# Scheduling of head-preparation steps around the pipelined attention loop on the tensor, scalar and vector engines

A Trainium2 kernel in raw Bass, reviewed for correctness before it was run.

## The reference

~~~python
import jax, jax.numpy as jnp
from jax import lax
import numpy as np
D_MODEL = 1024
BATCH = 1
SEQ = 512
DEPTH = 2
DEC_BATCH = 1
DEC_SEQ = 64
PAST_LEN = 256
CHUNK = 64
MLA_HEADS = 8
MLA_Q_RANK = 384
MLA_KV_RANK = 256
MLA_NOPE = 64
MLA_ROPE = 32
MLA_V = 64
MLA_SCALE = (MLA_NOPE + MLA_ROPE) ** -0.5
RET_HEADS = 4
RET_DK = 64
RET_DV = 128
BAND_HEADS = 8
BAND_HD = 64
BAND_PREV_CHUNKS = 8
BAND_WINDOW = BAND_PREV_CHUNKS * CHUNK
MAX_REL = 128
MEM_LEN = 256
MEM_HEADS = 4
MEM_HD = 128
D_FF = 4 * D_MODEL
N_BRANCH = 3
ROPE_THETA = 10000.0
EPS = 1e-6
Q_BLOCK = 128
NEG_INF = -1e30
IN_SIZES = (MLA_Q_RANK, MLA_KV_RANK, MLA_ROPE,
            RET_HEADS * RET_DK, RET_HEADS * RET_DK, RET_HEADS * RET_DV, RET_HEADS * RET_DV,
            BAND_HEADS * BAND_HD, BAND_HEADS * BAND_HD, BAND_HEADS * BAND_HD,
            N_BRANCH * D_MODEL)
IN_WIDTH = sum(IN_SIZES)
kernel_name = 'hybrid_mla_retention_band_stream_step'
def rms_norm(x, g):
    xf = x.astype(jnp.float32)
    y = xf * lax.rsqrt(jnp.mean(xf * xf, axis=-1, keepdims=True) + EPS)
    return (y * g.astype(jnp.float32)).astype(x.dtype)
def rope(x, pos):
    half = x.shape[-1] // 2
    inv = ROPE_THETA ** (-jnp.arange(half, dtype=jnp.float32) / half)
    ang = pos.astype(jnp.float32)[:, None] * inv[None, :]
    cos, sin = jnp.cos(ang)[:, None, :], jnp.sin(ang)[:, None, :]
    xf = x.astype(jnp.float32)
    x1, x2 = xf[..., :half], xf[..., half:]
    return jnp.concatenate([x1 * cos - x2 * sin, x2 * cos + x1 * sin], axis=-1).astype(x.dtype)
def split_cols(z):
    parts, start = [], 0
    for n in IN_SIZES:
        parts.append(z[..., start:start + n])
        start += n
    return parts
def mla_core(q_nope, q_pe, k_nope, k_pe, v, mask):
    s = (jnp.einsum('bqhd,bkhd->bhqk', q_nope, k_nope)
         + jnp.einsum('bqhd,bkd->bhqk', q_pe, k_pe)).astype(jnp.float32) * MLA_SCALE
    if mask is not None:
        s = jnp.where(mask, s, NEG_INF)
    p = jax.nn.softmax(s, axis=-1).astype(v.dtype)
    return jnp.einsum('bhqk,bkhd->bqhd', p, v)
def mla_prompt(q_nope, q_pe, k_nope, k_pe, v):
    B, S, H, _ = q_nope.shape
    nb = S // Q_BLOCK
    blocks = lambda t: t.reshape(B, nb, Q_BLOCK, H, t.shape[-1]).swapaxes(0, 1)
    k_chunk = jnp.arange(S) // CHUNK
    def one_block(args):
        i, qn, qp = args
        q_chunk = (i * Q_BLOCK + jnp.arange(Q_BLOCK)) // CHUNK
        return mla_core(qn, qp, k_nope, k_pe, v, k_chunk[None, :] <= q_chunk[:, None])
    o = lax.map(one_block, (jnp.arange(nb), blocks(q_nope), blocks(q_pe)))
    return o.swapaxes(0, 1).reshape(B, S, H, v.shape[-1])
def ret_log_decay():
    return jnp.log1p(-jnp.exp2(-5.0 - jnp.arange(RET_HEADS, dtype=jnp.float32)))
def retention_chunk(q, k, v, state, log_g):
    L = q.shape[1]
    idx = jnp.arange(L, dtype=jnp.float32)
    diff = idx[:, None] - idx[None, :]
    decay = jnp.where(diff >= 0, jnp.exp(log_g[:, None, None] * jnp.maximum(diff, 0.0)), 0.0)
    s = jnp.einsum('blhd,bmhd->bhlm', q, k) * decay[None]
    inner = jnp.einsum('bhlm,bmhe->blhe', s, v)
    cross = jnp.einsum('blhd,bhde->blhe', q, state) * jnp.exp(log_g[None, :] * (idx[:, None] + 1.0))[None, :, :, None]
    w = jnp.exp(log_g[None, :] * (L - 1.0 - idx[:, None]))
    new_state = state * jnp.exp(log_g * L)[None, :, None, None] + jnp.einsum('blhd,blhe,lh->bhde', k, v, w)
    return inner + cross, new_state
def retention_prompt(q, k, v, log_g):
    B, S, H, dk = q.shape
    nC = S // CHUNK
    to_chunks = lambda t: t.reshape(B, nC, CHUNK, H, t.shape[-1]).swapaxes(0, 1)
    def step(state, xs):
        qc, kc, vc = xs
        o, state = retention_chunk(qc, kc, vc, state, log_g)
        return state, o
    s0 = jnp.zeros((B, H, dk, v.shape[-1]), jnp.float32)
    state, o = lax.scan(step, s0, (to_chunks(q), to_chunks(k), to_chunks(v)))
    return o.swapaxes(0, 1).reshape(B, S, H, v.shape[-1]), state
def head_group_norm(o, g):
    mu = jnp.mean(o, axis=-1, keepdims=True)
    var = jnp.mean(jnp.square(o - mu), axis=-1, keepdims=True)
    y = (o - mu) * lax.rsqrt(var + EPS)
    return y.reshape(o.shape[0], o.shape[1], -1) * g.astype(jnp.float32)
def rel_bias(table, rel):
    return table[:, jnp.clip(rel, -MAX_REL, MAX_REL) + MAX_REL].astype(jnp.float32)
def band_core(q, k, v, bias, valid):
    s = jnp.einsum('bqhd,bkhd->bhqk', q, k).astype(jnp.float32) * (BAND_HD ** -0.5) + bias[None]
    if valid is not None:
        s = jnp.where(valid, s, NEG_INF)
    p = jax.nn.softmax(s, axis=-1).astype(v.dtype)
    return jnp.einsum('bhqk,bkhd->bqhd', p, v)
def band_prompt(q, k, v, table):
    B, S, H, D = q.shape
    nC = S // CHUNK
    span = BAND_WINDOW + CHUNK
    pad = ((0, 0), (BAND_WINDOW, 0), (0, 0), (0, 0))
    kp, vp = jnp.pad(k, pad), jnp.pad(v, pad)
    j = jnp.arange(span)
    bias = rel_bias(table, BAND_WINDOW + jnp.arange(CHUNK)[:, None] - j[None, :])
    qc = q.reshape(B, nC, CHUNK, H, D).swapaxes(0, 1)
    def one_chunk(args):
        c, qb = args
        kb = lax.dynamic_slice_in_dim(kp, c * CHUNK, span, axis=1)
        vb = lax.dynamic_slice_in_dim(vp, c * CHUNK, span, axis=1)
        valid = c * CHUNK - BAND_WINDOW + j >= 0
        return band_core(qb, kb, vb, bias, valid)
    o = lax.map(one_chunk, (jnp.arange(nC), qc))
    return o.swapaxes(0, 1).reshape(B, S, H, D)
def band_sample(q, k, v, cache_k, cache_v, table):
    L, W = q.shape[1], cache_k.shape[1]
    kpos = jnp.concatenate([jnp.arange(W) - W, jnp.arange(L)])
    bias = rel_bias(table, jnp.arange(L)[:, None] - kpos[None, :])
    return band_core(q, jnp.concatenate([cache_k, k], axis=1), jnp.concatenate([cache_v, v], axis=1), bias, None)
def memory_kv(mem, g, w_k, w_v):
    m = rms_norm(mem, g)
    return jnp.einsum('bmd,dhe->bmhe', m, w_k), jnp.einsum('bmd,dhe->bmhe', m, w_v)
def memory_attend(u, mk, mv, w_q, w_o):
    q = jnp.einsum('bsd,dhe->bshe', u, w_q)
    s = jnp.einsum('bshe,bmhe->bhsm', q, mk).astype(jnp.float32) * (MEM_HD ** -0.5)
    p = jax.nn.softmax(s, axis=-1).astype(mv.dtype)
    o = jnp.einsum('bhsm,bmhe->bshe', p, mv)
    return jnp.einsum('bshe,hed->bsd', o, w_o)
def trunk_layer(x, pos, l, P, mem_k, mem_v, past):
    B, S, _ = x.shape
    u = rms_norm(x, P['g_pre_mix'][l])
    z = jnp.einsum('bsd,de->bse', u, P['w_in'][l])
    zq, zkv, zpe, rq, rk, rv, rg, cq, ck, cv, zg = split_cols(z)
    heads = lambda t, h: t.reshape(B, S, h, -1)
    q_a = jnp.einsum('bsr,rhd->bshd', rms_norm(zq, P['g_mla_q'][l]), P['w_mla_uq'][l])
    q_nope, q_pe = q_a[..., :MLA_NOPE], rope(q_a[..., MLA_NOPE:], pos)
    ckv = rms_norm(zkv, P['g_mla_kv'][l])
    kpe = rope(zpe[:, :, None, :], pos)[:, :, 0, :]
    q_b = rope(heads(rq, RET_HEADS), pos).astype(jnp.float32)
    k_b = rope(heads(rk, RET_HEADS), pos).astype(jnp.float32) * (RET_DK ** -0.5)
    v_b = heads(rv, RET_HEADS).astype(jnp.float32)
    log_g = ret_log_decay()
    q_c, k_c, v_c = heads(cq, BAND_HEADS), heads(ck, BAND_HEADS), heads(cv, BAND_HEADS)
    table = P['band_rel_bias'][l]
    if past is None:
        ckv_all, kpe_all = ckv, kpe
    else:
        c_ckv, c_kpe, s_ret, c_bk, c_bv = past
        ckv_all = jnp.concatenate([c_ckv, ckv], axis=1)
        kpe_all = jnp.concatenate([c_kpe, kpe], axis=1)
    kv = jnp.einsum('bkr,rhd->bkhd', ckv_all, P['w_mla_ukv'][l])
    k_nope, v_a = kv[..., :MLA_NOPE], kv[..., MLA_NOPE:]
    if past is None:
        o_a = mla_prompt(q_nope, q_pe, k_nope, kpe_all, v_a)
        o_b, ret_state = retention_prompt(q_b, k_b, v_b, log_g)
        o_c = band_prompt(q_c, k_c, v_c, table)
        new = (ckv, kpe, ret_state.astype(x.dtype), k_c[:, -BAND_WINDOW:], v_c[:, -BAND_WINDOW:])
    else:
        o_a = mla_core(q_nope, q_pe, k_nope, kpe_all, v_a, None)
        o_b, ret_state = retention_chunk(q_b, k_b, v_b, s_ret.astype(jnp.float32), log_g)
        o_c = band_sample(q_c, k_c, v_c, c_bk, c_bv, table)
        new = (ckv, kpe, ret_state.astype(s_ret.dtype), k_c, v_c)
    y_b = (head_group_norm(o_b, P['g_ret_gn'][l]) * jax.nn.silu(rg.astype(jnp.float32))).astype(x.dtype)
    br_a = jnp.einsum('bse,ed->bsd', o_a.reshape(B, S, -1), P['w_br_a'][l])
    br_b = jnp.einsum('bse,ed->bsd', y_b, P['w_br_b'][l])
    br_c = jnp.einsum('bse,ed->bsd', o_c.reshape(B, S, -1), P['w_br_c'][l])
    gates = jax.nn.sigmoid((zg + P['b_gate'][l]).astype(jnp.float32)).astype(x.dtype)
    gates = gates.reshape(B, S, N_BRANCH, D_MODEL)
    merged = gates[:, :, 0] * br_a + gates[:, :, 1] * br_b + gates[:, :, 2] * br_c
    x = x + rms_norm(jnp.einsum('bsd,de->bse', merged, P['w_out'][l]), P['g_post_mix'][l])
    u = rms_norm(x, P['g_pre_mem'][l])
    x = x + rms_norm(memory_attend(u, mem_k, mem_v, P['w_mem_q'][l], P['w_mem_o'][l]), P['g_post_mem'][l])
    u = rms_norm(x, P['g_pre_ff'][l])
    h = jnp.square(jax.nn.relu(jnp.einsum('bsd,df->bsf', u, P['w_up'][l])))
    x = x + rms_norm(jnp.einsum('bsf,fd->bsd', h, P['w_down'][l]), P['g_post_ff'][l])
    return x, new
def setup_inputs(seed: int = 0) -> dict:
    key = jax.random.key(seed)
    ks = iter(jax.random.split(key, 40))
    nrm = lambda shape, scale: jax.random.normal(next(ks), shape, jnp.float32) * scale
    gain = lambda shape: 1.0 + nrm(shape, 0.05)
    bw = min(BAND_WINDOW, PAST_LEN)
    return {
        'x_prompt': nrm((BATCH, SEQ, D_MODEL), 1.0),
        'x_sample': nrm((DEC_BATCH, DEC_SEQ, D_MODEL), 1.0),
        'cache_mla_ckv': nrm((DEPTH, DEC_BATCH, PAST_LEN, MLA_KV_RANK), 1.0),
        'cache_mla_kpe': nrm((DEPTH, DEC_BATCH, PAST_LEN, MLA_ROPE), 1.0),
        'state_ret': nrm((DEPTH, DEC_BATCH, RET_HEADS, RET_DK, RET_DV), 1.0),
        'cache_band_k': nrm((DEPTH, DEC_BATCH, bw, BAND_HEADS, BAND_HD), 1.0),
        'cache_band_v': nrm((DEPTH, DEC_BATCH, bw, BAND_HEADS, BAND_HD), 1.0),
        'cache_mem_k': nrm((DEPTH, DEC_BATCH, MEM_LEN, MEM_HEADS, MEM_HD), 1.0),
        'cache_mem_v': nrm((DEPTH, DEC_BATCH, MEM_LEN, MEM_HEADS, MEM_HD), 1.0),
        'mem_prompt': nrm((BATCH, MEM_LEN, D_MODEL), 1.0),
        'g_pre_mix': gain((DEPTH, D_MODEL)),
        'w_in': nrm((DEPTH, D_MODEL, IN_WIDTH), D_MODEL ** -0.5),
        'g_mla_q': gain((DEPTH, MLA_Q_RANK)),
        'w_mla_uq': nrm((DEPTH, MLA_Q_RANK, MLA_HEADS, MLA_NOPE + MLA_ROPE), MLA_Q_RANK ** -0.5),
        'g_mla_kv': gain((DEPTH, MLA_KV_RANK)),
        'w_mla_ukv': nrm((DEPTH, MLA_KV_RANK, MLA_HEADS, MLA_NOPE + MLA_V), MLA_KV_RANK ** -0.5),
        'g_ret_gn': gain((DEPTH, RET_HEADS * RET_DV)),
        'band_rel_bias': nrm((DEPTH, BAND_HEADS, 2 * MAX_REL + 1), 0.2),
        'w_br_a': nrm((DEPTH, MLA_HEADS * MLA_V, D_MODEL), (MLA_HEADS * MLA_V) ** -0.5),
        'w_br_b': nrm((DEPTH, RET_HEADS * RET_DV, D_MODEL), (RET_HEADS * RET_DV) ** -0.5),
        'w_br_c': nrm((DEPTH, BAND_HEADS * BAND_HD, D_MODEL), (BAND_HEADS * BAND_HD) ** -0.5),
        'b_gate': nrm((DEPTH, N_BRANCH * D_MODEL), 0.02),
        'w_out': nrm((DEPTH, D_MODEL, D_MODEL), D_MODEL ** -0.5),
        'g_post_mix': gain((DEPTH, D_MODEL)),
        'g_pre_mem': gain((DEPTH, D_MODEL)),
        'g_mem': gain((DEPTH, D_MODEL)),
        'w_mem_q': nrm((DEPTH, D_MODEL, MEM_HEADS, MEM_HD), D_MODEL ** -0.5),
        'w_mem_k': nrm((DEPTH, D_MODEL, MEM_HEADS, MEM_HD), D_MODEL ** -0.5),
        'w_mem_v': nrm((DEPTH, D_MODEL, MEM_HEADS, MEM_HD), D_MODEL ** -0.5),
        'w_mem_o': nrm((DEPTH, MEM_HEADS, MEM_HD, D_MODEL), (MEM_HEADS * MEM_HD) ** -0.5),
        'g_post_mem': gain((DEPTH, D_MODEL)),
        'g_pre_ff': gain((DEPTH, D_MODEL)),
        'w_up': nrm((DEPTH, D_MODEL, D_FF), D_MODEL ** -0.5),
        'w_down': nrm((DEPTH, D_FF, D_MODEL), D_FF ** -0.5),
        'g_post_ff': gain((DEPTH, D_MODEL)),
    }
def reference(x_prompt, x_sample, cache_mla_ckv, cache_mla_kpe, state_ret, cache_band_k, cache_band_v,
              cache_mem_k, cache_mem_v, mem_prompt, g_pre_mix, w_in, g_mla_q, w_mla_uq, g_mla_kv, w_mla_ukv,
              g_ret_gn, band_rel_bias, w_br_a, w_br_b, w_br_c, b_gate, w_out, g_post_mix, g_pre_mem, g_mem,
              w_mem_q, w_mem_k, w_mem_v, w_mem_o, g_post_mem, g_pre_ff, w_up, w_down, g_post_ff):
    P = dict(g_pre_mix=g_pre_mix, w_in=w_in, g_mla_q=g_mla_q, w_mla_uq=w_mla_uq, g_mla_kv=g_mla_kv,
             w_mla_ukv=w_mla_ukv, g_ret_gn=g_ret_gn, band_rel_bias=band_rel_bias, w_br_a=w_br_a,
             w_br_b=w_br_b, w_br_c=w_br_c, b_gate=b_gate, w_out=w_out, g_post_mix=g_post_mix,
             g_pre_mem=g_pre_mem, w_mem_q=w_mem_q, w_mem_o=w_mem_o, g_post_mem=g_post_mem,
             g_pre_ff=g_pre_ff, w_up=w_up, w_down=w_down, g_post_ff=g_post_ff)
    pos_p = jnp.arange(x_prompt.shape[1])
    pos_s = cache_mla_ckv.shape[2] + jnp.arange(x_sample.shape[1])
    xp, xs = x_prompt, x_sample
    new_p = [[] for _ in range(7)]
    new_s = [[] for _ in range(5)]
    for l in range(DEPTH):
        mk, mv = memory_kv(mem_prompt, g_mem[l], w_mem_k[l], w_mem_v[l])
        xp, st_p = trunk_layer(xp, pos_p, l, P, mk, mv, None)
        xs, st_s = trunk_layer(xs, pos_s, l, P, cache_mem_k[l], cache_mem_v[l],
                               (cache_mla_ckv[l], cache_mla_kpe[l], state_ret[l], cache_band_k[l], cache_band_v[l]))
        for acc, t in zip(new_p, st_p + (mk, mv)):
            acc.append(t)
        for acc, t in zip(new_s, st_s):
            acc.append(t)
    stack = lambda ts: jnp.stack(ts, axis=0)
    return (xp, xs,
            stack(new_p[0]), stack(new_p[1]), stack(new_p[2]), stack(new_p[3]), stack(new_p[4]),
            stack(new_p[5]), stack(new_p[6]),
            stack(new_s[0]), stack(new_s[1]), stack(new_s[2]), stack(new_s[3]), stack(new_s[4]))
_drawn_inputs = setup_inputs
def setup_inputs(seed=0):
    import zlib
    import numpy as np
    out = dict(_drawn_inputs(seed))
    spreads = {}
    factors = {'g_mla_q': 6.287, 'b_gate': 7.125}
    for name, (base, spread) in spreads.items():
        noise = np.random.default_rng([zlib.crc32(name.encode()), seed]).standard_normal(out[name].shape)
        drawn = base * np.exp(spread * noise) if base else spread * noise
        out[name] = __import__('jax').numpy.asarray(drawn.astype(out[name].dtype))
    for name, factor in factors.items():
        out[name] = (out[name] * factor).astype(out[name].dtype)
    return out
~~~

## The kernel before

This version deadlocked:

~~~text
DeadlockException: Deadlock detected!
simulate(): machine quiescent with 21 timeline(s) still parked — deadlock:
  core 0 I-11116: parked on SemWait { wait: SyncWait { sync_type: semaphore, id: 118, ant_name: Some("out_done"), wait_mode: sem_ge_reg, wait_value: None, wait_reg: Some("DVE_tmp_11100") }, receive_overhead_ns: 7 }
  core 0 I-11117: parked on DeviceAcquire { device: Engine { engine: DVE, component: WAIT_STAGE }, role: OTHER, parts: DeviceParts { mask: 65535, mode: 0 } }
  core 0 I-14194: parked on SemWait { wait: SyncWait { sync_type: semaphore, id: 131, ant_name: Some("phase_done"), wait_mode: sem_ge_reg, wait_value: None, wait_reg: Some("SP_tmp_14191") }, receive_overhead_ns: 0 }
  core 0 I-616: parked on DeviceAcquire { device: Engine { engine: PE, component: WAIT_STAGE }, role: OTHER, parts: DeviceParts { mask: 65535, mode: 0 } }
  core 0 I-616: parked on SemWait { wait: SyncWait { sync_type: semaphore, id: 105, ant_name: Some("job_free"), wait_mode: sem_ge_reg, wait_value: None, wait_reg: Some("PE_tmp_613") }, receive_overhead_ns: 29 }
  core 0 I-617: parked on DeviceAcquire { device: Engine { engine: PE, component: WAIT_STAGE }, role: OTHER, parts: DeviceParts { mask: 65535, mode: 0 } }
  core 0 I-618: parked on DeviceAcquire { device: Engine { engine: PE, component: WAIT_STAGE }, role: OTHER, parts: DeviceParts { mask: 65535, mode: 0 } }
[cut]
~~~

Parts that the change does not touch are left out, as marked.

~~~python
from contextlib import ExitStack
import numpy as np
import concourse.bass as bass
from concourse import mybir
F32 = mybir.dt.float32
F32R = mybir.dt.float32r
ALU = mybir.AluOpType
ACT = mybir.ActivationFunctionType
AX_X = mybir.AxisListType.X
P = 128
DEPTH = 2
D = 1024
SEQ, DEC, PAST, MEM = 512, 64, 256, 256
NT = SEQ + DEC
HALF = NT // 2
KEYS = NT + PAST
KT = D // P
MLA_HEADS, NOPE, ROPE, MLA_V = 8, 64, 32, 64
QK = NOPE + ROPE
QR, CR = 384 // P, 256 // P
RET_HEADS, RET_DK, RET_DV = 4, 64, 128
BAND_HEADS, BAND_HD = 8, 64
MEM_HEADS, MEM_HD = 4, 128
FF = 4 * D
FF_CHUNKS = FF // D
OT = 512 // P
CHUNK = 64
EPS = 1e-6
NEG = -1e30
U_MLA_IN = QR + CR + 1
U_BRANCH = KT + KT // 2
U_RET = 2 * (2 + 2 * 2)
U_BAND = 4 * 3
U_MEM = MEM_HEADS * 3
U_FF = 2 * FF // P
_UNITS = U_MLA_IN + MLA_HEADS + 3 * U_BRANCH + U_RET + U_BAND + KT + U_MEM + KT // 2 + U_FF
UNITS = (_UNITS + 3) // 4 * 4
SPARE = UNITS - _UNITS
RING, RAW = 4, 2
LEAD = RING
GAINS = {}
_c = 0
for _n, _w in (("pre_mix", KT), ("post_mix", KT), ("pre_mem", KT), ("mem", KT), ("post_mem", KT),
               ("pre_ff", KT), ("post_ff", KT), ("mla_q", QR), ("mla_kv", CR), ("ret_gn", RET_HEADS),
               ("b_gate", 3 * KT)):
    GAINS[_n] = _c
    _c += _w
NGAIN = _c
CONST = {}
_c = 0
for _n, _w in (("ident", P), ("ones", P), ("rot_ret", P), ("rot_pe", P), ("first", P), ("neg", P),
               ("cross", 2 * P), ("decay", RET_HEADS * P), ("w_prompt", RET_HEADS), ("w_sample", RET_HEADS),
               ("g_prompt", 2), ("g_sample", 2)):
    CONST[_n] = _c
    _c += _w
NCONST = _c
Q_TILES = [(i * P, P, [(0, (i + 1) * P)], [(j * P, P, j) for j in range(i + 1)]) for i in range(SEQ // P)]
Q_TILES.append((SEQ, DEC, [(NT, PAST), (SEQ, DEC)], [(0, P, 4), (P, P, 5), (2 * P, DEC, 6)]))
MEM_TILES = [(i * P, P, [(0, MEM)], [(0, P, 0), (P, P, 1)]) for i in range(SEQ // P)]
MEM_TILES.append((SEQ, DEC, [(MEM, MEM)], [(0, P, 2), (P, P, 3)]))
NQ = len(Q_TILES)
V_TOKENS = [(i * P, P, i) for i in range(SEQ // P)]
ITEMS = (MLA_HEADS + BAND_HEADS + MEM_HEADS) * NQ
I_BAND = MLA_HEADS * NQ
I_MEM = I_BAND + BAND_HEADS * NQ
def plan(groups, per_group, offsets):
    at = {}
    for g in range(1, groups):
        for step, off in enumerate(offsets):
            assert off < per_group - 2
            at.setdefault(max(0, (g - 1) * per_group + off), []).append((g, step))
    return at
PLAN_MLA = plan(MLA_HEADS, NQ, (-1, 0, 1, 2))
PLAN_BAND = plan(BAND_HEADS // 2, 2 * NQ, (1, 3, 5, 7))
PLAN_MEM = plan(MEM_HEADS, NQ, (-1, 0, 1, 2))
HALVES = [(0, HALF, 0), (512, HALF, HALF)]
JOBS = 258
DVE_FREED = JOBS - 3 * KT
GATES = 3 * KT + RET_HEADS
REQS = 25
READY = 27
STORES = 2 + 2 * 2 + 2 * (BAND_HEADS // 2) + 2 * MEM_HEADS
PHASES = 4
def build(nc, x_in, mem_in, w_in, ckv_in, kpe_in, state_in, bandk_in, bandv_in, memk_in, memv_in,
          bias_in, gain_in, const_in, rope_in, y_out, ckv_out, kpe_out, retp_out, rets_out,
          bandk_out, bandv_out, memk_out, memv_out):
    with ExitStack() as ctx:
        def sb(name, cols, dt=F32):
            return ctx.enter_context(nc.sbuf_tensor(name, [P, cols], dt))
        def bank(name, n):
            return ctx.enter_context(nc.psum_tensor(name, [P, 512 * n], F32))
        def sem(name):
            return ctx.enter_context(nc.semaphore(name))
        def tiles(ap, k):
            return ap.rearrange("p (k n) -> p k n", k=k)
        x_sb = sb("x", KT * NT)
        m_sb = sb("m", KT * NT)
        tmp_sb = sb("tmp", 2 * NT)
        rstd = sb("rstd", NT)
        q_sb = sb("q", 2 * NT)
        k_sb = sb("k", 2 * KEYS)
        v_sb = sb("v", 2 * 7 * P)
        prob_sb = sb("prob", 2 * 512)
        probT = sb("probT", 512)
        bias_sb = sb("bias", 2 * 512)
        cs_sb = sb("cs", 2 * NT)
        const = sb("const", NCONST)
        gain = sb("gain", NGAIN)
        small = sb("small", 16)
        raw = sb("raw", RAW * D)
        w_hi = sb("w_hi", RING * D, F32R)
        w_lo = sb("w_lo", RING * D, F32R)
        arena = sb("arena", 3 * KT * NT + 2 * QR * NT + 2 * CR * KEYS, F32R)
        X, M = tiles(x_sb[:, :], KT), tiles(m_sb[:, :], KT)
        TMP, Q, K = tiles(tmp_sb[:, :], 2), tiles(q_sb[:, :], 2), tiles(k_sb[:, :], 2)
        V = v_sb[:, :].rearrange("p (s t n) -> p s t n", s=2, t=7)
        PROB, BIAS = tiles(prob_sb[:, :], 2), tiles(bias_sb[:, :], 2)
        COS, SIN = cs_sb[:, 0:NT], cs_sb[:, NT:2 * NT]
        SQ = Q
        vT = tmp_sb[:, 0:KEYS]
        RAWS = tiles(raw[:, :], RAW)
        WHI, WLO = tiles(w_hi[:, :], RING), tiles(w_lo[:, :], RING)
        ZQ = tiles(m_sb[:, 0:QR * NT], QR)
        CKV = tiles(m_sb[:, QR * NT:QR * NT + CR * KEYS], CR)
        ST = tiles(k_sb[:, KEYS:KEYS + 6 * P], 6)
        KW = V[:, 1]
        QX = Q[:, 1]
# ... lines 128 to 130 left out
        U_HL = region(U0, KT, NT), region(U0 + KT * NT, KT, NT)
        O_HL = region(O0, OT, NT), region(O0 + OT * NT, OT, NT)
        ZQ_HL = region(Z0 - 0, QR, NT), region(Z0 + QR * NT, QR, NT)
        CKV_HL = region(Z0 + 2 * QR * NT, CR, KEYS), region(Z0 + 2 * QR * NT + CR * KEYS, CR, KEYS)
        H_HL = region(O0, KT, NT), region(Z0, KT, NT)
        MEM_HL = region(Z0, KT, MEM), region(Z0 + KT * MEM, KT, MEM)
# ... lines 137 to 148 left out
        IDENT = cst("ident", 0, P)
        ONES = cst("ones", 0, P)
# ... lines 151 to 168 left out
        def _(pe):
# ... lines 170 to 173 left out
            with pe.Fori(0, DEPTH) as l:
                n = dict(job=0, unit=0, freed=0, gate=0, sq=0, squ=0, ready=0, item=0)
                at = dict(job=0, unit=0)
                owner = [("job_free", -2), ("job_free", -1)]
                def slot(freed_by="dve"):
                    s = n["job"] % 2
                    who, i = owner[s]
                    if who == "job_free":
                        pe.wait_ge(job_free, l * DVE_FREED + at["job"] + i + 3)
                    else:
                        pe.wait_ge(gate_done, l * GATES + i + 1)
# ... lines 185 to 192 left out
                def evicted():
                    pe.wait_ge(job_free, l * DVE_FREED + at["job"] + n["freed"] + 2)
                def settle():
                    pe.sem_inc(settled[0], 1)
# ... lines 197 to 199 left out
                def unit():
                    pe.wait_ge(lo_done, l * UNITS + at["unit"] + n["unit"] + 3)
                    s = n["unit"] % RING
                    n["unit"] += 1
                    return s
                def project(s, kt, hl, at_col=0, step=P, m=P, pieces=HALVES, each_ready=False, freed_by="dve",
                            k0=0):
                    ps = slot(freed_by)
                    for k in range(kt):
                        if each_ready and k % 2 == 0:
                            wait_ready()
                        c = at_col + k * step
                        for w, x in ((WHI, hl[0]), (WHI, hl[1]), (WLO, hl[0])):
                            for po, nn, so in pieces:
# ... lines 214 to 228 left out
                            mm = pe.matmul(ps[:, po:po + nn], ONES, SQ[:, k % 2, so:so + nn],
                                           start=(k == 0), stop=(k == kt - 1))
                        if k < kt - 2:
                            mm.then_inc(sq_used, 1)
                    mm.then_inc(job_done, 1)
                def turn_values(toks):
                    evicted()
                    ps = slot()
                    for c, w, t in toks:
                        o = (t // 4) * 512 + (t % 4) * P
                        mm = pe.transpose(ps[0:w, o:o + P], vT[:, c:c + w], IDENT)
                    mm.then_inc(job_done, 1)
                def scores(i, head):
                    qs, q0, kr, mask, tile = head["q"], head["rows"][0], head["rows"], head["mask"], head["tiles"]
                    t0, nq, segs, _ = tile[i]
                    it = n["item"]
                    s = it % 2
                    pe.wait_ge(probs, l * ITEMS + it + 1)
                    if nq < P:
                        settle()
                    o = 0
                    for c, w in segs:
                        msk = mask and nq == P
                        mm = pe.matmul(score_ps[s][0:nq, o:o + w], Q[kr[0]:kr[1], qs, t0:t0 + nq],
                                       K[kr[0]:kr[1], head["k"], c:c + w], start=True, stop=not msk)
                        if msk:
                            mm = pe.matmul(score_ps[s][0:nq, w - P:w], cst("first", 0, P, 0, 1),
                                           cst("neg", 0, P, 0, 1), start=False, stop=True)
                        o += w
                    mm.then_inc(score_done, 1)
                    n["item"] += 1
                def turn(it, i, head):
                    t0, nq, _, kts = head["tiles"][i]
                    pe.wait_ge(probs, l * ITEMS + it + 3)
                    pe.wait_ge(turned, l * ITEMS + it + 1)
                    if nq < P:
                        settle()
                    for j, (c, w, _) in enumerate(kts):
                        mm = pe.transpose(turn_ps[0:w, j * P:j * P + nq], PROB[0:nq, it % 2, c:c + w],
                                          cst("ident", 0, nq, 0, nq))
                    mm.then_inc(turn_done, 1)
                def weigh(it, i, head):
                    t0, nq, _, kts = head["tiles"][i]
                    pe.wait_ge(turned, l * ITEMS + it + 2)
                    pe.wait_ge(out_free, l * ITEMS + it + 1)
                    v0, v1, o0 = head["v"]
                    for j, (c, w, t) in enumerate(kts):
                        mm = pe.matmul(out_ps[o0:o0 + v1 - v0, 0:nq], V[0:w, head["vs"], t, v0:v1],
                                       probT[0:w, j * P:j * P + nq], start=(j == 0), stop=(j == len(kts) - 1))
                    mm.then_inc(out_done, 1)
                def attend(heads, steps, when):
                    flat = [(h, i) for h in heads for i in range(NQ)]
                    base = n["item"]
                    groups = {0: steps(0)}
                    for step in groups[0]:
                        step()
                    evicted()
                    for h, i in flat[:2]:
                        scores(i, h)
                    for j in range(len(flat) + 1):
                        if j:
                            weigh(base + j - 1, flat[j - 1][1], flat[j - 1][0])
                        if j < len(flat):
                            turn(base + j, flat[j][1], flat[j][0])
                        if j + 2 < len(flat):
                            if flat[j + 2][1] == 0:
                                evicted()
                            scores(flat[j + 2][1], flat[j + 2][0])
                        for g, step in when.get(j, ()):
                            if g not in groups:
                                groups[g] = steps(g)
                            groups[g][step]()
                    pe.wait_ge(out_free, l * ITEMS + n["item"] + 1)
                def branch():
                    for e2 in range(KT // 2):
                        for e in range(2):
                            project(unit(), KT, U_HL, freed_by="act")
                        s = unit()
                        for e in range(2):
                            project(s, OT, O_HL, at_col=e * OT * P)
                stat(KT)
                for i in range(QR + CR + 1):
                    project(unit(), KT, U_HL, each_ready=(i == 0))
                stat(QR)
                stat(CR)
                evicted()
                plain(cst("rot_pe", 0, QK, 0, QK), TMP[0:QK, 0], m=QK)
                wait_ready()
                def steps_mla(h):
                    s = []
                    def queries():
                        s.append(unit())
                        project(s[0], QR, ZQ_HL, step=QK, m=QK)
                    def keys_values():
                        project(s[0], CR, CKV_HL, at_col=QR * QK)
                        project(s[0], CR, CKV_HL, at_col=QR * QK, pieces=[(0, PAST, NT)])
                    def rotate():
                        evicted()
                        plain(cst("rot_pe", 0, QK, 0, QK), Q[0:QK, h % 2], m=QK)
                    return [queries, keys_values, rotate,
                            lambda: turn_values(V_TOKENS + [(NT, P, 4), (NT + P, P, 5), (SEQ, DEC, 6)])]
                heads = [dict(q=h % 2, k=h % 2, rows=(0, QK), mask=True, tiles=Q_TILES, vs=h % 2,
                              v=(0, MLA_V, (h % 2) * MLA_V)) for h in range(MLA_HEADS)]
                attend(heads, steps_mla, PLAN_MLA)
                branch()
                for p in range(RET_HEADS // 2):
                    project(unit(), KT, U_HL)
                    project(unit(), KT, U_HL)
                    evicted()
                    plain(cst("rot_ret", 0, P), Q[:, 0])
                    plain(cst("rot_ret", 0, P), K[:, 0])
                    evicted()
                    ps = slot()
                    for c, w, t in V_TOKENS + [(SEQ, DEC, 4)]:
                        mm = pe.transpose(ps[0:w, t * P:(t + 1) * P], K[:, 0, c:c + w], IDENT)
                    mm.then_inc(job_done, 1)
                    for j in range(2):
                        r0, r1 = j * RET_DK, (j + 1) * RET_DK
                        project(unit(), KT, U_HL)
                        turn_values(V_TOKENS + [(SEQ, DEC, 4)])
                        ps = slot()
                        for c, w, t in V_TOKENS + [(SEQ, DEC, 4)]:
                            mm = pe.matmul(ps[0:w, t * P:t * P + w], K[r0:r1, 0, c:c + w], Q[r0:r1, 0, c:c + w],
                                           start=True, stop=True)
# ... lines 353 to 361 left out
                        for c, w, t in V_TOKENS + [(SEQ, DEC, 4)]:
                            cross = t > 0
                            mm = pe.matmul(ps[:, t * P:t * P + w], V[:, 0, t, :], prob_sb[:, t * P:t * P + w],
                                           start=True, stop=not cross)
                            if cross:
                                st = ST[r0:r1, t - 1 if t < 4 else 4, :]
# ... lines 368 to 378 left out
                def steps_band(p):
                    def values():
                        turn_values(V_TOKENS + [(SEQ, DEC, 6)])
                        pe.wait_ge(kv_loaded[p % 2], (l * 4 + p // 2 + 1) * 32)
                    return [lambda: project(unit(), KT, U_HL)] * 3 + [values]
                heads = [dict(q=h // 2 % 2, k=h // 2 % 2, rows=((h % 2) * 64, (h % 2) * 64 + 64), mask=False,
                              tiles=Q_TILES, vs=h // 2 % 2, v=((h % 2) * 64, (h % 2) * 64 + 64, (h % 2) * 64))
# ... lines 386 to 412 left out
                with pe.Fori(0, FF_CHUNKS) as c:
                    at["job"], at["unit"] = c * (2 * KT), c * (2 * KT)
                    for e in range(KT):
                        project(unit(), KT, U_HL)
                    for e in range(KT):
                        if e == 0:
                            evicted()
                        project(unit(), KT, H_HL)
                at["job"] = at["unit"] = 0
                n["unit"] += (FF_CHUNKS - 1) * 2 * KT
                for k in ("job", "freed"):
# ... lines 424 to 444 left out
        def _(act):
            def load(g, u):
                act.dma_start(RAWS[:, u % RAW, :], w_in[bass.ds(g, 1)].rearrange("a p n -> p (a n)"))\
                    .then_inc(raw_loaded[u % RAW], 16)
            def hi(g, turn, u):
                act.wait_ge(raw_loaded[u % RAW], (turn + u // RAW + 1) * 16)
                act.activation(WHI[:, u % RING, :], RAWS[:, u % RAW, :], ACT.Copy).then_inc(hi_done, 1)
            load(0, 0)
            load(1, 1)
            for u in range(LEAD - 1):
                hi(u, 0, u)
                act.wait_ge(lo_done, u + 3)
                if u < 2:
                    load(u + 2, u + 2)
            act.wait_ge(c_loaded, 16)
            act.wait_ge(x_loaded, 16)
            with act.Fori(0, DEPTH) as l:
                n = dict(job=0, unit=0, gate=0, squ=0, sq=0, ask=0, item=0)
                at = dict(job=0, unit=0)
                def place():
                    u = n["unit"]
                    act.wait_ge(job_done, l * JOBS + at["job"] + n["job"] + 1)
                    hi(None, l * (UNITS // RAW) + at["unit_raw"], u + 3)
                    act.wait_ge(lo_done, l * UNITS + at["unit"] + u + 2 + 1 + 2)
                    load(l * UNITS + at["unit"] + (u + 4), u + 4)
                    n["unit"] += 1
                at["unit_raw"] = 0
                def asked():
                    n["ask"] += 1
                    act.wait_ge(act_asked, l * REQS + n["ask"])
                def squares(src, kt, w=NT):
                    asked()
                    for k in range(kt):
                        if k >= 2:
                            n["squ"] += 1
                            act.wait_ge(sq_used, l * SQ_USES + n["squ"] + 1)
                        act.activation(SQ[:, k % 2, 0:w], src(k), ACT.Square).then_inc(sq_ready, 1)
                    n["job"] += 1
                    root(rstd[:, 0:w])
                def root(ap):
                    asked()
                    act.activation(ap, ap, ACT.Sqrt).then_inc(act_done, 1)
                def exps(i, head):
                    it = n["item"]
                    _, nq, segs, _ = head["tiles"][i]
                    w = sum(s[1] for s in segs)
                    act.wait_ge(negmax, l * ITEMS + it + 1)
                    src = score_ps[it % 2][0:nq, 0:w] if not head["bias"] else PROB[0:nq, it % 2, 0:w]
                    act.activation(PROB[0:nq, it % 2, 0:w], src, ACT.Exp,
                                   bias=small[0:nq, it % 2 * 4 + 1:it % 2 * 4 + 2],
                                   accum_out=small[0:nq, it % 2 * 4 + 2:it % 2 * 4 + 3]).then_inc(exp_done, 1)
                    n["item"] += 1
                def attend(heads, steps, when):
                    flat = [(h, i) for h in heads for i in range(NQ)]
                    for step in steps(0):
                        step()
                    exps(0, flat[0][0])
                    for j in range(len(flat)):
                        if j + 1 < len(flat):
                            exps(flat[j + 1][1], flat[j + 1][0])
                        for g, step in when.get(j, ()):
                            steps(g)[step]()
                def branch(b):
                    asked()
                    for e in range(KT):
                        place()
                        n["job"] += 1
                        act.wait_ge(job_done, l * JOBS + n["job"] + 1)
                        act.activation(halves(TMP[:, e % 2]), job_halves((n["job"] - 1) % 2), ACT.Sigmoid,
                                       bias=g_col("b_gate", b * KT + e)).then_inc(gate_done, 1)
                        n["gate"] += 1
                        if e % 2:
                            place()
                            n["job"] += 2
                squares(lambda k: X[:, k], KT)
                for _ in range(U_MLA_IN):
                    place()
                    n["job"] += 1
                squares(lambda k: ZQ[:, k], QR)
                squares(lambda k: CKV[:, k, 0:NT], CR)
                n["job"] += 1
                def count(jobs, places=0):
                    def step():
                        for _ in range(places):
                            place()
                        n["job"] += jobs
                    return step
                def steps_mla(h):
                    return [count(1, 1), count(2), count(1), count(1)]
                heads = [dict(tiles=Q_TILES, bias=False) for h in range(MLA_HEADS)]
                attend(heads, steps_mla, PLAN_MLA)
                branch(0)
                for p in range(RET_HEADS // 2):
                    place()
                    n["job"] += 1
                    place()
                    n["job"] += 1 + 2 + 1
                    for j in range(2):
                        place()
                        n["job"] += 5
                        n["job"] += 2
                        root(rstd[:, :])
                        place()
                        n["job"] += 1
                        act.wait_ge(job_done, l * JOBS + n["job"] + 1)
                        act.activation(halves(TMP[:, 0]), job_halves((n["job"] - 1) % 2), ACT.Sigmoid)\
                            .then_inc(gate_done, 1)
                        n["gate"] += 1
                branch(1)
# ... lines 554 to 573 left out
                with act.Fori(0, FF_CHUNKS) as c:
                    at["job"], at["unit"], at["unit_raw"] = c * (2 * KT), c * (2 * KT), c * (2 * KT // RAW)
                    for _ in range(2 * KT):
                        place()
                        n["job"] += 1
                at["job"] = at["unit"] = at["unit_raw"] = 0
                n["unit"] += (FF_CHUNKS - 1) * 2 * KT
                n["job"] += (FF_CHUNKS - 1) * 2 * KT
# ... lines 582 to 589 left out
        def _(dve):
# ... lines 591 to 600 left out
            with dve.Fori(0, DEPTH) as l:
                n = dict(job=0, freed=0, gate=0, ready=0, ask=0, done=0, item=0, store=0)
                at = dict(job=0)
                def job():
                    n["job"] += 1
                    dve.wait_ge(job_done, l * JOBS + at["job"] + n["job"] + 1)
                    return (n["job"] - 1) % 2
                def skip():
# ... lines 609 to 651 left out
                def norm_split(src, name, kt, hl, w=NT, each=True):
                    for k in range(0, kt, 2):
# ... lines 654 to 660 left out
                        dve.drain()
                    if not each:
                        is_ready(v.tensor_copy(small[:, 12:13], small[:, 13:14]))
                def post_norm(name):
# ... lines 665 to 681 left out
                    v.tensor_tensor(buf[p0:p1, :], buf[p0:p1, :], rstd[p0:p1, :], ALU.add)
                    dve.drain()
                    return v.tensor_scalar(buf[p0:p1, :], buf[p0:p1, :], scale, None, ALU.mult)
                def maxima(i, head):
                    it = n["item"]
                    s = it % 2
                    t0, nq, segs, _ = head["tiles"][i]
                    w = sum(x[1] for x in segs)
                    dve.wait_ge(score_done, l * ITEMS + it + 1)
                    src = score_ps[s][0:nq, 0:w]
                    if head["bias"] is not None:
                        h = head["bias"]
                        if i == 0:
                            dve.wait_ge(b_loaded[h % 2], (l * 4 + h // 2 + 1) * 16)
                        b0 = 512 - w if nq == P else P
                        v.scalar_tensor_tensor(out=PROB[0:nq, s, 0:w], in0=src, scalar=BAND_HD ** -0.5,
                                               in1=BIAS[0:nq, h % 2, b0:b0 + w], op0=ALU.mult, op1=ALU.add)
                        dve.drain()
                        src = PROB[0:nq, s, 0:w]
                    v.tensor_reduce(small[0:nq, s * 4 + 1:s * 4 + 2], src, AX_X, ALU.max, negate=True)\
                        .then_inc(negmax, 1)
                    n["item"] += 1
                def normalise(it, i, head):
                    s = it % 2
                    t0, nq, segs, kts = head["tiles"][i]
                    w = sum(x[1] for x in segs)
                    dve.wait_ge(exp_done, l * ITEMS + it + 1)
                    v.reciprocal(small[0:nq, s * 4 + 3:s * 4 + 4], small[0:nq, s * 4 + 2:s * 4 + 3])
                    dve.drain()
                    v.tensor_scalar(PROB[0:nq, s, 0:w], PROB[0:nq, s, 0:w], small[0:nq, s * 4 + 3:s * 4 + 4], None,
                                    ALU.mult).then_inc(probs, 1)
                def copy_turned(it, i, head):
                    t0, nq, segs, kts = head["tiles"][i]
                    dve.wait_ge(turn_done, l * ITEMS + it + 1)
                    dve.wait_ge(out_done, l * ITEMS + it + 1)
                    full = [k for k in kts if k[1] == P]
                    part = [k for k in kts if k[1] < P]
                    a = probT[:, 0:len(full) * P].rearrange("p (k n) -> p k n", n=P)[:, :, 0:nq]
                    b = turn_ps[:, 0:len(full) * P].rearrange("p (k n) -> p k n", n=P)[:, :, 0:nq]
                    ins = v.tensor_copy(a, b)
                    for k in part:
                        j = len(full)
                        ins = v.tensor_copy(probT[0:k[1], j * P:j * P + nq], turn_ps[0:k[1], j * P:j * P + nq])
                    ins.then_inc(turned, 1)
                def split_output(it, i, head):
                    t0, nq, _, _ = head["tiles"][i]
                    dve.wait_ge(out_done, l * ITEMS + it + 2)
                    ot, o0, o1 = head["o"]
                    split(out_ps[o0:o1, 0:nq], O_HL[0][o0:o1, ot, t0:t0 + nq], O_HL[1][o0:o1, ot, t0:t0 + nq])\
                        .then_inc(out_free, 1)
                def attend(heads, steps, when):
                    flat = [(h, i) for h in heads for i in range(NQ)]
                    base = n["item"]
                    for step in steps(0):
                        step()
                    maxima(0, flat[0][0])
                    for j in range(len(flat) + 1):
                        if j < len(flat):
                            normalise(base + j, flat[j][1], flat[j][0])
                        if j + 1 < len(flat):
                            maxima(flat[j + 1][1], flat[j + 1][0])
                        if j:
                            split_output(base + j - 1, flat[j - 1][1], flat[j - 1][0])
                            for g, step in when.get(j - 1, ()):
                                steps(g)[step]()
                        if j < len(flat):
                            copy_turned(base + j, flat[j][1], flat[j][0])
                def branch(first):
                    squares_may_start()
                    for e in range(KT):
                        if e % 2 == 0:
                            skip()
                            skip()
                        s = job()
                        n["gate"] += 1
                        dve.wait_ge(gate_done, l * GATES + n["gate"])
                        if first:
                            free(v.tensor_tensor(halves(M[:, e]), job_halves(s), halves(TMP[:, e % 2]), ALU.mult))
                        else:
                            v.tensor_tensor(halves(TMP[:, e % 2]), job_halves(s), halves(TMP[:, e % 2]), ALU.mult)
                            dve.drain()
                            free(v.tensor_tensor(M[:, e], M[:, e], TMP[:, e % 2], ALU.add))
                dve.wait_ge(layer_loaded, (l + 1) * 16 * LAYER_LOADS)
                dve.sem_inc(settled[1], 1)
                squares_may_start()
                inv_root(1.0 / D)
                norm_split(lambda k: X[:, k], "pre_mix", KT, U_HL)
                for k in range(QR):
                    copy_job(ZQ[:, k])
                for k in range(CR):
                    copy_job(CKV[:, k, 0:NT])
                copy_job(TMP[:, 0])
                squares_may_start()
                inv_root(1.0 / (QR * P))
                for k in range(QR):
                    v.scalar_tensor_tensor(out=ZQ[:, k], in0=ZQ[:, k], scalar=g_col("mla_q", k), in1=rstd[:, :],
                                           op0=ALU.mult, op1=ALU.mult)
                squares_may_start()
                split(m_sb[:, 0:QR * NT], arena[:, Z0:Z0 + QR * NT], arena[:, Z0 + QR * NT:Z0 + 2 * QR * NT])
                dve.drain()
                inv_root(1.0 / (CR * P))
                for k in range(CR):
                    v.scalar_tensor_tensor(out=CKV[:, k, 0:NT], in0=CKV[:, k, 0:NT], scalar=g_col("mla_kv", k),
                                           in1=rstd[:, :], op0=ALU.mult, op1=ALU.mult)
                dve.drain()
                z = Z0 + 2 * QR * NT
                split(m_sb[:, QR * NT:QR * NT + CR * KEYS], arena[:, z:z + CR * KEYS],
                      arena[:, z + CR * KEYS:z + 2 * CR * KEYS])
# ... lines 790 to 801 left out
                def steps_mla(h):
# ... lines 803 to 813 left out
                    def rotate():
# ... lines 815 to 819 left out
                        free(v.tensor_tensor(Q[NOPE:QK, b], Q[NOPE:QK, b], rstd[NOPE:QK, :], ALU.add))
                    def values():
                        s = job()
                        v.tensor_copy(V[:, b, 0:4, 0:MLA_V], tiles(job_ps[s][:, 0:512], 4)[:, :, NOPE:P])
                        v.tensor_copy(V[:, b, 4:6, 0:MLA_V], tiles(job_ps[s][:, 512:768], 2)[:, :, NOPE:P])
                        free(v.tensor_copy(V[0:DEC, b, 6, 0:MLA_V], job_ps[s][0:DEC, 768 + NOPE:768 + P]))
                    return [queries, keys_values, rotate, values]
                heads = [dict(tiles=Q_TILES, bias=None,
                              o=(h // 2, h % 2 * 64, h % 2 * 64 + 64)) for h in range(MLA_HEADS)]
# ... lines 829 to 919 left out
                def steps_band(p):
                    b = p % 2
                    def keys():
                        wait_stores()
                        copy_job(K[:, b, 0:NT])
                    def values():
                        s = job()
                        v.tensor_copy(V[:, b, 0:4, :], tiles(job_ps[s][:, 0:512], 4))
                        free(v.tensor_copy(V[0:DEC, b, 6, :], job_ps[s][0:DEC, 768:768 + P]))
                        store()
                        store()
                    return [lambda: copy_job(Q[:, b]), keys, lambda: copy_job(vT[:, 0:NT]), values]
                heads = [dict(tiles=Q_TILES, bias=h, o=(h // 2, h % 2 * 64, h % 2 * 64 + 64))
                         for h in range(BAND_HEADS)]
# ... lines 934 to 954 left out
                def steps_mem(h):
# ... lines 956 to 960 left out
                    def values_t():
                        s = job()
                        free(v.tensor_copy(vT[:, 0:MEM], job_ps[s][:, 0:MEM]))
                    def values():
                        s = job()
                        free(v.tensor_copy(V[:, b, 0:2, :], tiles(job_ps[s][:, 0:256], 2)))
                        store()
                        store()
                    def queries():
                        s = job()
                        free(v.tensor_scalar(halves(Q[:, b]), job_halves(s), MEM_HD ** -0.5, None, ALU.mult))
                    return [keys, values_t, values, queries]
                heads = [dict(tiles=MEM_TILES, bias=None, o=(h, 0, P)) for h in range(MEM_HEADS)]
                attend(heads, steps_mem, PLAN_MEM)
# ... lines 975 to 983 left out
                with dve.Fori(0, FF_CHUNKS) as c:
                    at["job"] = c * (2 * KT)
                    for e in range(KT):
                        s = job()
                        v.tensor_scalar(halves(TMP[:, e % 2]), job_halves(s), 0.0, None, ALU.max)
                        dve.drain()
                        v.tensor_tensor(TMP[:, e % 2], TMP[:, e % 2], TMP[:, e % 2], ALU.mult)
# ... lines 991 to 995 left out
                    dve.drain()
                at["job"] = 0
                for k in ("job", "freed"):
                    n[k] += (FF_CHUNKS - 1) * 2 * KT
# ... lines 1000 to 1076 left out
SQUARES = 7 * KT + QR + CR
SQ_USES = 7 * (KT - 2) + QR - 2
ROOTS = 9 + RET_HEADS
LAYER_LOADS = 5
RET_LOADS = 2
DVE_PHASES = 5
# ... lines 1083 to 1133 left out
def kernel(**inputs):
# ... lines 1135 to 1142 left out
    def add(*parts):
        u = np.concatenate(parts, 1)
        units.append(np.pad(u, ((0, 0), (0, D - u.shape[1]))))
    sizes = (384, 256, 32, 256, 256, 512, 512, 512, 512, 512, 3072)
    off = np.concatenate([[0], np.cumsum(sizes)])
    zq, zkv, zpe, rq, rk, rv, rg, cq, ck, cv, zg = off[:11]
    for l in range(DEPTH):
        w = a["w_in"][l]
# ... lines 1151 to 1188 left out
        for _ in range(SPARE):
            units.append(np.zeros((P, D), np.float32))
        assert len(units) == (l + 1) * UNITS
    for _ in range(LEAD):
        units.append(np.zeros((P, D), np.float32))
    def col(x):
        return x.reshape(DEPTH, -1, P).transpose(0, 2, 1)
# ... lines 1196 to 1221 left out
    args = [nc.dram_tensor("in_" + k, v.shape, F32, kind="ExternalInput").ap() for k, v in arrays.items()]
    args += [nc.dram_tensor("out_" + k, s, F32, kind="ExternalOutput").ap() for k, s in outs.items()]
# ... lines 1224 to 1240 left out
~~~

## The change

Each attention phase prepares the next head's queries, keys and values while the current head's items flow through scores, softmax, transpose and weighted sum. The change makes `plan` the single source for every preparation step. A new slot `-1` holds all of group 0 and any group 1 step whose offset falls before the first item. All three engines run `when[-1]` ahead of the pipeline, so no item slot has to carry more projection jobs than the two PSUM job buffers can hold.

~~~diff
--- before.py
+++ after.py
@@ -63,13 +63,13 @@
 ITEMS = (MLA_HEADS + BAND_HEADS + MEM_HEADS) * NQ
 I_BAND = MLA_HEADS * NQ
 I_MEM = I_BAND + BAND_HEADS * NQ
 def plan(groups, per_group, offsets):
-    at = {}
+    at = {-1: [(0, step) for step in range(len(offsets))]}
     for g in range(1, groups):
         for step, off in enumerate(offsets):
             assert off < per_group - 2
-            at.setdefault(max(0, (g - 1) * per_group + off), []).append((g, step))
+            at.setdefault((g - 1) * per_group + off, []).append((g, step))
     return at
 PLAN_MLA = plan(MLA_HEADS, NQ, (-1, 0, 1, 2))
 PLAN_BAND = plan(BAND_HEADS // 2, 2 * NQ, (1, 3, 5, 7))
 PLAN_MEM = plan(MEM_HEADS, NQ, (-1, 0, 1, 2))
@@ -278,11 +278,11 @@
                     mm.then_inc(out_done, 1)
                 def attend(heads, steps, when):
                     flat = [(h, i) for h in heads for i in range(NQ)]
                     base = n["item"]
-                    groups = {0: steps(0)}
-                    for step in groups[0]:
-                        step()
+                    groups = [steps(g) for g in range(1 + max(g for w in when.values() for g, _ in w))]
+                    for g, step in when[-1]:
+                        groups[g][step]()
                     evicted()
                     for h, i in flat[:2]:
                         scores(i, h)
                     for j in range(len(flat) + 1):
@@ -294,10 +294,8 @@
                             if flat[j + 2][1] == 0:
                                 evicted()
                             scores(flat[j + 2][1], flat[j + 2][0])
                         for g, step in when.get(j, ()):
-                            if g not in groups:
-                                groups[g] = steps(g)
                             groups[g][step]()
                     pe.wait_ge(out_free, l * ITEMS + n["item"] + 1)
                 def branch():
                     for e2 in range(KT // 2):
@@ -495,10 +493,10 @@
                                    accum_out=small[0:nq, it % 2 * 4 + 2:it % 2 * 4 + 3]).then_inc(exp_done, 1)
                     n["item"] += 1
                 def attend(heads, steps, when):
                     flat = [(h, i) for h in heads for i in range(NQ)]
-                    for step in steps(0):
-                        step()
+                    for g, step in when[-1]:
+                        steps(g)[step]()
                     exps(0, flat[0][0])
                     for j in range(len(flat)):
                         if j + 1 < len(flat):
                             exps(flat[j + 1][1], flat[j + 1][0])
@@ -731,10 +729,10 @@
                         .then_inc(out_free, 1)
                 def attend(heads, steps, when):
                     flat = [(h, i) for h in heads for i in range(NQ)]
                     base = n["item"]
-                    for step in steps(0):
-                        step()
+                    for g, step in when[-1]:
+                        steps(g)[step]()
                     maxima(0, flat[0][0])
                     for j in range(len(flat) + 1):
                         if j < len(flat):
                             normalise(base + j, flat[j][1], flat[j][0])
~~~

## The check

The check is the build for the chip, then a run in the instruction-level simulator with its race detector on. The run must end, and the outputs must be finite and agree with the reference within bounds. The ways it can end:

A. it passes
B. a data race: two accesses to the same memory (SBUF, PSUM or DRAM) that nothing orders, a PSUM bank conflict among them
C. a semaphore race: a wait that different increments can meet, or an increment or clear that is not ordered with a wait and can change what the wait sees
D. deadlock or hang: instructions wait on each other for ever, whether the build finds the cycle, the simulator stops, or the run times out
E. NaN or inf turns up in an output or on the way
F. wrong values: finite, but they differ from the reference by more than the check allows
G. a read of memory that was never written or still holds another tile's data, or an access out of bounds
H. the build refuses the kernel: no space, an operand or instruction that the hardware rules do not allow, or a check of the builder such as low-precision accumulation
I. the chip stops the program with an error

## The review, before the run

**The old stop.** `max(0, ...)` put (1,0) and (1,1) of MLA in slot 0, which is 1 + 2 = 3 jobs. PE runs slot j before `weigh(j)`. DVE runs slot j after `split_output(j)`, which needs `weigh(j)`. With two job buffers the third `slot()` waits on a `job_free` that DVE cannot reach. This matches the dump: PE on `job_free`, DVE on `out_done`.

**New table.** MLA and MEM have `at[-1]` = (0,0..3),(1,0), then `at[0]`=(1,1), `at[1]`=(1,2), `at[2]`=(1,3), `at[4]`=(2,0). BAND offsets are all positive, so only group 0 moves into `-1`, in the same order. DVE looks up `j - 1` only under `if j`, so slot -1 is not run twice. Job order is the same on all three engines, so the `n["job"]` counts still agree. The jobs still sum to 258 per layer.

**Job slots, MLA.** PE calls `evicted()` after `at[-1]`, so both buffers are free. Slot 0 then issues two jobs, which fit. In steady state (g,0) is at 5(g-1)-1 and (g,1) one item later. The second job of (g,1) needs (g,0) freed. DVE frees it after `split_output(5(g-1)-1)`, whose `weigh` PE issued earlier in the same trip. Closed.

**`evicted()` inside steps.**
- `rotate` at item 1 needs slot 0 freed, which follows `split_output(0)`; `weigh(0)` opens PE trip 1.
- `turn_values` at item 2 needs slot 1 freed; `weigh(1)` opens trip 2.
- The head-change `evicted()` at trip 3 needs slot 2 freed; `weigh(2)` precedes it.
- BAND: the last step is at 7 and the head change at 8, so the same argument holds.

**Pipeline semaphores.** The offsets imply starting values of `probs` 2, `turned` 1, `out_done` 1, `out_free` 1.
- `scores(it)` waits for normalise(it-2), which follows exp(it-2), so the score bank is free.
- `copy_turned(it)` waits for weigh(it-1) before overwriting `probT`.
- exp(it) overwrites `PROB[it%2]` only after `negmax`, which DVE raises after `copy_turned(it-2)` saw the transpose finish.
- `weigh` waits on `out_free`, so `out_ps` is safe.

**Early (1,0).** In MLA it writes `Q[:,1]`, which aliases `SQ`. The last square and its matmul precede this job's `job_done`. Head 0 reads `Q[:,0]`. In MEM it writes the head 1 keys into buffer 1, whose last PE readers ended with band group 3.

**ACT.** `place()` in (1,0) waits for head 0's jobs, which need no exponential. Its `lo_done` wait concerns weight units already placed. `exps(0)` therefore follows without a cycle.

**PE closures.** `groups` is now built eagerly. `steps_mla` and `steps_band` only create closures, and `unit()` runs inside the steps. The shared list `s` survives because each group is built once. PE's `steps_mem` is not visible, and an eager `unit()` there would disturb unit order.

**PSUM, shapes and numerics.** MLA and BAND sample scores use two `start=True` segments in disjoint columns with no later accumulation. The mask matmul follows its own start directly. Sample transposes and copies agree on 64 rows and columns. No arithmetic changed.

**Least trust.** The DMA side is not visible. MEM's (1,0) may now wait for head 0's output stores before any MEM item has run. That is harmless if the storing queue reaches them without waiting for MEM items, which is the natural order. The cache waits deserve the same caution: BAND's `kv_loaded` wait is at item 7 and must not sit behind a bias load gated on a later item. If MEM's cache wait sat in its first step, it would cycle with `weigh`; the BAND pattern suggests it does not. The later phases were also not reached by the stopped run, so a race or wrong value there would be new.

Every suspicion in the visible code closes. The remaining doubt is in code not shown.

A 0.52, B 0.13, C 0.04, D 0.15, E 0.03, F 0.08, G 0.03, H 0.01, I 0.01

Forecast: A.

## The result

The version passed the check.

## Why

**What the earlier stop settles.** The old `plan` used `max(0, (g - 1) * per_group + off)`. For MLA this put (1,0) and (1,1) in slot 0. Those are one `queries` job and two `keys_values` jobs, three jobs for two buffers (`s = n["job"] % 2`).

Take the code order first. On PE, trip 0 of the loop in `attend` runs `turn`, `scores`, then the slot 0 steps; `weigh` of item 0 stands later, at the top of trip 1. On DVE, `split_output` of item 0 stands in trip 1, ahead of the slot 0 steps that free those jobs.

So the third `slot()` on PE waits for `job_free` from DVE. DVE waits in `split_output` for `out_done`, which only PE's later `weigh` raises. The dump agrees: PE is parked on `job_free` and DVE on `out_done`.

**Slot 0 now.** For MLA `at[-1]` holds (0,0) to (0,3) and (1,0), and slot 0 holds only (1,1). DVE runs `for g, step in when[-1]:` before `maxima(0, flat[0][0])`, so all six jobs of that list are freed without any attention item. Slot 0 then needs two buffers and has two. There is no spare. Moving (1,0) early on PE alone, and leaving it behind `split_output` on DVE, would bring back a cycle.

**Later slots.** Step (2,0) is at 4 and (2,1) at 5. The second job of (2,1) needs (2,0) freed. DVE does that in trip 5, after `split_output` of item 4. PE issued that item's `weigh` at the top of its own trip 5. The `evicted()` calls in `rotate` and `turn_values` and at the head change close the same way: each needs the previous slot freed, and `weigh` opens the trip.

**One table, three engines.** PE, ACT and DVE walk the same list, so job and unit numbers agree. DVE looks up `when.get(j - 1, ())` only under `if j:`. Without that guard, trip 0 would find key -1 and run the preparation twice, and its job count would run ahead of PE's.

**Closures on PE.** `queries` does `s.append(unit())` and `keys_values` reads `s[0]`. The list `groups` builds each group once, so both see one `s`. Calling `steps(g)[step]()` on PE, as ACT and DVE do, would give `keys_values` an empty list and stop the build with an index error.

**The early write of Q.** `SQ = Q`, and the query job of head 1 goes to buffer 1. The squares' matmuls precede that job on PE, and DVE touches the result only after `job_done`. Head 0 reads buffer 0. PE's `evicted()` after `when[-1]` keeps `scores` behind the writes of head 0.

**ACT.** `place()` in (1,0) waits for `job_done` of an earlier job, which needs no exponential, and for `raw_loaded` and `lo_done` of weight units; the code that raises `lo_done` is in lines left out. Nothing shown there needs an exponential, so it can stand before `exps(0, flat[0][0])`.

**Not settled.** The dump gives no wait values and no trip numbers, so the match with item 0 of MLA rests on the count. The starting values of the semaphores and most of the DMA side are in lines left out; the pass is the evidence for them. A version that keeps the clamp but reads slot -1 was not run, nor was any placement of the steps other than the old and the new one.

## On a chip

No chip run is shown. The wait cycle and its removal follow from the code's counts and do not depend on timing. The Trainium skill's VectorE page states that back-to-back Vector instructions do not make a read-after-write safe on trn2; the code puts `dve.drain()` between most of the dependent pairs shown, such as `reciprocal` and the scaling after it. Between the scaling of `ZQ` and its `split` only `squares_may_start()` is printed, whose body is left out, so whether every pair is separated cannot be told from the code shown.

## The review in hindsight

The review was right. The deciding step was to place both engines' steps in one order: "PE runs slot j before `weigh(j)`. DVE runs slot j after `split_output(j)`, which needs `weigh(j)`." From that, three jobs in slot 0 explain the old stop and two jobs fit.

It then took the same rule through the steady state, the `evicted()` calls and the head changes instead of stopping at slot 0. It also checked that DVE does not run slot -1 twice, that PE's shared list `s` survives eager construction, and that the early query job does not hit `SQ`.

Its doubts were about lines left out, mainly the stores and cache waits of the band and memory phases, and it named them as such. No real flaw is visible; the chance of 0.52 reflects those lines more than anything in the code it could read.

## What to carry to other kernels

When preparation work is interleaved with a pipelined loop, write down for each engine where the work stands relative to the loop's own waits, then count the jobs issued before the consumer can free the first one. That count must not exceed the buffers. Distrust a clamp such as `max(0, ...)` in a schedule table, because it can merge two slots at the edge that fit apart everywhere else. When a slot is moved ahead of the loop, move it on every engine, and check that none of them picks it up a second time.
